# A change to a kernel

A Trainium2 kernel in raw Bass. Each change is traced through the code before it is run; then its result is given, and at the end why.

## The inputs

From the reference program:

~~~python
D_MODEL = 1024
BATCH = 1
SEQ = 1024
DEPTH = 1
D_FF = 2816
CONV_WIDTH = 1024
CONV_HEADS = 16
CONV_K = 3
SSM_WIDTH = 512
SSM_GROUP = 16
SSM_GROUPS = SSM_WIDTH // SSM_GROUP
SSM_STATE = 64
DT_MIN = 0.001
DT_MAX = 0.1
N_MOD = 9
EPS = 1e-6
IN_COLS = 3 * CONV_WIDTH + SSM_WIDTH + 2 * D_MODEL
kernel_name = "hybrid_shortconv_s5_macaron_block"
_drawn_inputs = setup_inputs
def setup_inputs(seed: int = 0) -> dict:
    key = jax.random.key(seed)
    ks = jax.random.split(key, 32)
    L, D, G, P, H = DEPTH, D_MODEL, SSM_GROUPS, SSM_STATE, SSM_GROUP
    nrm = lambda k, shape, s: jax.random.normal(k, shape, jnp.float32) * s
    gain = lambda k: 1.0 + 0.02 * jax.random.normal(k, (L, D), jnp.float32)
    a_im_base = jnp.pi * jnp.arange(P, dtype=jnp.float32)
    return {
        "x": nrm(ks[0], (BATCH, SEQ, D), 1.0),
        "c": nrm(ks[1], (BATCH, D), 1.0),
        "w_ada": nrm(ks[2], (L, D, N_MOD * D), 0.5 * D ** -0.5),
        "b_ada": nrm(ks[3], (L, N_MOD * D), 0.01),
        "g_ffn1": gain(ks[4]),
        "w1_a": nrm(ks[5], (L, D, D_FF), D ** -0.5),
        "w3_a": nrm(ks[6], (L, D, D_FF), D ** -0.5),
        "w2_a": nrm(ks[7], (L, D_FF, D), D_FF ** -0.5),
        "g_mix": gain(ks[8]),
        "w_in": nrm(ks[9], (L, D, IN_COLS), D ** -0.5),
        "conv_w": nrm(ks[10], (L, CONV_K, CONV_WIDTH), CONV_K ** -0.5),
        "w_conv_out": nrm(ks[11], (L, CONV_WIDTH, D), CONV_WIDTH ** -0.5),
        "a_re": -0.5 + nrm(ks[12], (L, G, P), 0.01),
        "a_im": a_im_base + nrm(ks[13], (L, G, P), 0.01),
        "b_re": nrm(ks[14], (L, G, P, H), (2.0 * H) ** -0.5),
        "b_im": nrm(ks[15], (L, G, P, H), (2.0 * H) ** -0.5),
        "c_re": nrm(ks[16], (L, G, H, P), P ** -0.5),
        "c_im": nrm(ks[17], (L, G, H, P), P ** -0.5),
        "log_dt": jax.random.uniform(ks[18], (L, G), jnp.float32,
                                     math.log(DT_MIN), math.log(DT_MAX)),
        "d_skip": nrm(ks[19], (L, SSM_WIDTH), 1.0),
        "w_glu": nrm(ks[20], (L, SSM_WIDTH, SSM_WIDTH), SSM_WIDTH ** -0.5),
        "w_ssm_out": nrm(ks[21], (L, SSM_WIDTH, D), SSM_WIDTH ** -0.5),
        "w_out": nrm(ks[22], (L, D, D), D ** -0.5),
        "g_ffn2": gain(ks[23]),
        "w1_b": nrm(ks[24], (L, D, D_FF), D ** -0.5),
        "w3_b": nrm(ks[25], (L, D, D_FF), D ** -0.5),
        "w2_b": nrm(ks[26], (L, D_FF, D), D_FF ** -0.5),
        "g_final": 1.0 + 0.02 * jax.random.normal(ks[27], (D,), jnp.float32),
    }
def setup_inputs(seed=0):
    import zlib
    import numpy as np
    out = dict(_drawn_inputs(seed))
    spreads = {}
    factors = {'b_ada': 5.455,
     'g_ffn1': 8.0,
     'g_mix': 8.0,
     'a_re': 64.0,
     'a_im': 64.0,
     'b_re': 64.0,
     'b_im': 64.0,
     'c_re': 64.0,
     'c_im': 64.0,
     'log_dt': 64.0,
     'w_glu': 25.608,
     'g_ffn2': 64.0,
     'g_final': 9.717,
     'd_skip': 8.0,
     'w_ssm_out': 7.726}
    for name, (base, spread) in spreads.items():
        noise = np.random.default_rng([zlib.crc32(name.encode()), seed]).standard_normal(out[name].shape)
        drawn = base * np.exp(spread * noise) if base else spread * noise
        out[name] = __import__('jax').numpy.asarray(drawn.astype(out[name].dtype))
    for name, factor in factors.items():
        out[name] = (out[name] * factor).astype(out[name].dtype)
    return out
~~~

## The kernel

This version passes the check below. Parts that the changes do not touch are left out, as marked.

~~~python
from contextlib import ExitStack
import concourse.bass as bass
from concourse import mybir
F32 = mybir.dt.float32
F32R = mybir.dt.float32r
ACT = mybir.ActivationFunctionType
ALU = mybir.AluOpType
P = 128
D = 1024
T = 1024
KD = D // P
HALF = T // 2
J = 8
# ... lines 14 to 19 stand in the diff
NT = G * H // P
LEVELS = 7
PAD = C // 2
NMOD = 9 * KD
# ... lines 24 to 27 left out
A_, B_, C_, D_ = range(4)
# ... lines 29 to 31 left out
        for n, (_, count) in enumerate(CHUNKS):
# ... lines 33 to 49 left out
class At:
    def __init__(self, slab, unit, g, h):
        self.slab, self.unit, self.g, self.h = slab, unit, g, h
def starts():
    at, slab, unit, g, h = {}, 0, [0, 0, 0, 0], 0, 0
    for name, slabs, units, gs, hs in phases():
        at[name] = At(slab, tuple(unit), g, h)
# ... lines 57 to 63 stand in the diff
    return j % 3 == 1
class Steps:
    def __init__(self, engine, semaphore):
        self.engine, self.semaphore, self.base, self.k = engine, semaphore, 0, 0
    def then(self, instruction):
        instruction.then_inc(self.semaphore, 1)
        self.k += 1
        self.engine.wait_ge(self.semaphore, self.base + self.k)
# ... lines 72 to 77 left out
def block_kernel(nc, a, out):
    at = starts()
    with ExitStack() as ctx:
# ... lines 81 to 86 left out
        KB = 1024
        rX, rH, rM, rA = region(32 * KB), region(64 * KB), region(64 * KB), region(16 * KB)
        rRaw, rW, rS = region(16 * KB), region(16 * KB), region(8 * KB)
        def sb(name, shape, offset, dt=F32):
            return nc.alloc_sbuf_tensor_at(name, shape, dt, offset=offset)
# ... lines 92 to 94 left out
        x_res = sb("x_res", [P, KD, T], rX)
        h_high = sb("h_high", [P, KD, T], rH, F32R)
        h_low = sb("h_low", [P, KD, T], rH + 32 * KB, F32R)
        g_high = sb("g_high", [P, KD, T], rM, F32R)
        g_low = sb("g_low", [P, KD, T], rM + 32 * KB, F32R)
        s0 = sb("s0", [P, T], rS)
        s1 = sb("s1", [P, T], rS + 4 * KB)
        stage = (s0, s1)
        x_rows = sb("x_rows", [P, J, D], rH)
# ... lines 104 to 109 stand in the diff
        u_all = sb("u_all", [P, NT, T], rM)
        y_all = sb("y_all", [P, NT, T], rM + 16 * KB)
        s_high = sb("s_high", [P, NT, T], rM + 32 * KB, F32R)
        s_low = sb("s_low", [P, NT, T], rM + 48 * KB, F32R)
        y_chunk = sb("y_chunk", [P, 8, C], rM + 32 * KB)
        c_rows = sb("c_rows", [H, 2, KP, P], rM + 36 * KB)
        ca = sb("ca", [P, 4, 2, 9, H], rX)
# ... lines 117 to 120 left out
        u_chunk = sb("u_chunk", [P, 8, C], rX + 25088)
# ... lines 122 to 133 left out
        def small(name, shape, dt=F32):
            size = 4
            for n in shape[1:]:
                size *= n
            return sb(name, shape, region((size + 31) // 32 * 32), dt)
        ident = small("ident", [P, P])
        ones = small("ones", [P, P])
        v_rows = small("v_rows", [P, P])
        e_rows = small("e_rows", [NT + KD, P])
        vt = small("vt", [P, P + NT + KD])
        cond = small("cond", [P, KD])
        mod = small("mod", [P, NMOD])
# ... lines 146 to 151 stand in the diff
        q = [sb(f"q{n}", [P, KP], rM + 52 * KB + 192 + 64 * n) for n in range(8)]
        b_in = sb("b_in", [P, 2, KP, H], rM + 53 * KB)
        pv = sb("pv", [P, 2, J, KP], rM + 55 * KB)
        tmp = sb("tmp", [P, 2, 4 * 9 * H], rM + 59 * KB)
        pw = sb("pw", [P, 2, 9, KP], rA + 9 * KB)
        lv = sb("lv", [P, LEVELS, 3, KP], rA + 9 * KB + 1152)
        b_bar = sb("b_bar", [P, 2, KP, H], rA + 9 * KB + 2496)
        c_mat = sb("c_mat", [P, 2, KP, H], rA + 9 * KB + 4544)
        assert top[0] <= nc.sbuf_usable_end, top[0]
        B_ADA, GN, CW, DS, GF = 8, (80, 88, 96), 104, P, P + NT
        SH, SC, GT = (0, 24, 48), (8, 32, 56), (16, 40, 64)
        unit = [ctx.enter_context(nc.psum_tensor(f"unit_{x}", [P, T], F32)) for x in "abcd"]
        x_kept = nc.dram_tensor("x_kept", (P, KD * T), F32).ap()
        u_kept = nc.dram_tensor("u_kept", (NT, P, T), F32).ap()
        y_kept = nc.dram_tensor("y_kept", (NT, P, T), F32).ap()
        sg_kept = nc.dram_tensor("sg_kept", (16, P, T), F32).ap()
        def sem(name):
            return ctx.enter_context(nc.semaphore(name))
# ... lines 170 to 174 left out
        unit_free = [sem(f"unit_free_{x}") for x in "abcd"]
        rows_loaded = sem("rows_loaded")
        x_loaded = [sem(f"x_loaded{j}") for j in range(J)]
# ... lines 178 to 181 left out
        setup_full = sem("setup_full")
        vt_ready = sem("vt_ready")
        cond_ready = sem("cond_ready")
# ... lines 185 to 192 stand in the diff
        h_ready = sem("h_ready")
        g_split = sem("g_split")
        g_ready = sem("g_ready")
# ... lines 196 to 202 stand in the diff
        ssm_full = sem("ssm_full")
        u_loaded = sem("u_loaded")
        toep_loaded = sem("toep_loaded")
# ... lines 206 to 228 left out
        def _(sp):
# ... lines 230 to 255 left out
            def ffn(name, w1, w3, w2, with_ada):
# ... lines 257 to 259 left out
                for n, (f0, count) in enumerate(CHUNKS):
                    here = at[f"{name}.up{n}"].slab
                    many = (4, 3, 0)[n] if with_ada else 0
                    def up(i, e0=0):
# ... lines 264 to 266 left out
                        if many:
                            first, turn0 = ((16, 0), (48, 8))[n]
# ... lines 269 to 319 left out
        def _(pool):
# ... lines 321 to 343 left out
        def _(pe):
            def take(u, uses):
                if not (isinstance(uses, int) and uses == 0):
                    pe.wait_ge(unit_free[u], uses)
            def product(u, slot, high, low, kts, ready=None, row=None, s=None):
                for k in range(kts):
# ... lines 350 to 356 left out
                    for part, (w, x) in enumerate(((wh, high), (wh, low), (wl, high))):
                        for half in range(2):
                            t = slice(512 * half, 512 * half + 512)
                            last = pe.matmul(unit[u][:, t], w, x[:, k, t], start=(k == 0 and part == 0),
# ... lines 361 to 364 left out
            def all_used(s, last):
                last.then_inc(slab_used, 1)
                pe.wait_ge(slab_used, s + 1)
                pe.sem_inc(slab_half, 1)
            def slab(s, slot, u, uses, high, low, kts, ready=None):
                pe.wait_ge(slab_split, 2 * s + 1)
                take(u, uses)
                last = product(u, slot, high, low, kts, ready=ready, s=s)
                if kts > KD // 2:
                    last.then_inc(slab_used, 1)
                else:
                    all_used(s, last)
# ... lines 377 to 379 left out
            pe.transpose(unit[A_][:, P:P + NT + KD], e_rows[:, :], ident[0:NT + KD, 0:NT + KD]).then_inc(setup_full, 1)
            for j in range(J):
# ... lines 382 to 384 left out
                for m in range(KD):
                    last = pe.transpose(unit[u][:, m * P:(m + 1) * P], x_rows[:, j, m * P:(m + 1) * P], ident[:, :])
                last.then_inc(setup_full, 1)
            def ada_tiles(w, count, u):
                for t in range(count):
                    last = pe.matmul(unit[u][:, t:t + 1], w[:, t * P:(t + 1) * P], ones[:, 0:1], start=True, stop=True)
                last.then_inc(ada_full, 1)
            def statistics(n, uses):
                take(A_, uses)
# ... lines 394 to 401 stand in the diff
                        pe.wait_ge(sq_done, 2 * KD * n + 2 * (KD - 1) + half + 1)
# ... lines 403 to 409 stand in the diff
                    take(u, uses[u])
                for half in range(2):
                    t = slice(HALF * half, HALF * half + HALF)
                    for k in range(KD):
# ... lines 414 to 416 left out
                        for u in (A_, B_):
                            wh, wl = w_high[:, u, k, :], w_low[:, u, k, :]
                            for part, (w, x) in enumerate(((wh, h_high), (wh, h_low), (wl, h_high))):
                                last = pe.matmul(unit[u][:, t], w, x[:, k, t], start=(k == 0 and part == 0),
                                                 stop=(k == KD - 1 and part == 2))
                            if half == 1 and k == KD // 2 - 1:
                                last.then_inc(slab_half, 1)
                            if half == 1 and k == KD - 1:
                                last.then_inc(slab_used, 1)
# ... lines 426 to 443 left out
            def back(m, i, e):
                pe.wait_ge(y_gained, m + 1)
                take(e, ends.unit[e] + i)
                for j in range(J):
                    last = pe.transpose(unit[e][:, j * P:(j + 1) * P], y_gain[:, e, j * P:(j + 1) * P], ident[:, :])
                last.then_inc(out_full, 1)
# ... lines 450 to 458 left out
            def ffn(name, with_ada):
                for n, (_, count) in enumerate(CHUNKS):
# ... lines 461 to 469 left out
                    else:
                        with pe.Fori(0, KD // 2) as i:
                            down(f"{name}.down{n}", count, i)
            ffn("ffn1", True)
# ... lines 474 to 481 stand in the diff
                for k in range(KP):
# ... lines 483 to 488 stand in the diff
                    slab(here.slab + 4 * t + q_, q_ % 2, q_ % 2, here.unit[q_ % 2] + 2 * t + q_ // 2, h_high, h_low, KD)
                pe.wait_ge(ba_ready, t + 1)
                take(D_, here.unit[D_] + 2 * t)
                take(C_, here.unit[C_] + 2 * t)
                for kk in range(4):
                    for part in range(2):
                        col = (2 * kk + part) * P
                        last = pe.transpose(unit[C_][:, col:col + P],
                                            ba[:, kk, part, :, :].rearrange("p j h -> p (j h)"), ident[:, :])
                last.then_inc(ssm_full, 1)
                for g2 in range(2):
                    rows = slice(NS * g2, NS * g2 + NS)
                    for kk in range(4):
                        col = (4 * g2 + kk) * P
                        for part in range(2):
                            last = pe.matmul(unit[D_][0:H, col:col + P], b_now[rows, kk, part, :],
                                             ca[rows, kk, part, 0:8, :].rearrange("p d h -> p (d h)"),
                                             start=(part == 0), stop=(part == 1))
                last.then_inc(ssm_full, 1)
                pe.wait_ge(unit_free[C_], here.unit[C_] + 2 * t + 1)
                pe.wait_ge(u_loaded, 128 * (t + 1))
                for g2 in range(2):
                    for kk in range(4):
                        for part in range(2):
                            col = (2 * kk + part) * P
                            last = pe.matmul(unit[C_][NS * g2:NS * g2 + NS, col:col + P],
# ... lines 515 to 523 left out
                for g2 in range(2):
                    rows = slice(NS * g2, NS * g2 + NS)
                    for kk in range(4):
                        dst = unit[D_][:, (4 * g2 + kk) * P:(4 * g2 + kk + 1) * P]
                        pe.matmul(dst, toep[:, 4 * g2 + kk, :], u_chunk[:, 2 * kk + g2, :], start=True, stop=False)
                        for part in range(2):
                            last = pe.matmul(dst, ca[rows, kk, part, 1:9, :].rearrange("p d h -> p (d h)"),
# ... lines 531 to 548 left out
            with pe.Fori(0, 2) as i:
                for e in range(2):
                    pe.wait_ge(slab_split, 2 * (here.slab + 2 * i + e) + 2)
                    for half in range(2):
                        u = 2 * e + half
                        take(u, here.unit[u] + i)
                        last = product(u, e, s_high, s_low, NT, ready=(s_ready, NT), row=lambda k: 2 * k + half)
# ... lines 556 to 564 left out
            pe.wait_ge(acc_done, ACC[3] + 2 * (KD - 1))
            pe.wait_ge(sq_done, 8 * KD)
            take(C_, ends.unit[C_])
            for j in range(J):
                t = slice(j * P, (j + 1) * P)
                pe.matmul(unit[C_][:, j:j + 1], s1[:, t], ones[:, 0:1], start=True, stop=False)
                last = pe.matmul(unit[C_][:, j:j + 1], s0[:, t], ones[:, 0:1], start=False, stop=True)
            last.then_inc(stat_full, 1)
        @block.scalar
        def _(act):
            own = Steps(act, act_step)
            act.wait_ge(vt_ready, 1)
# ... lines 577 to 608 stand in the diff
            norm(0, 0)
            def up(name, n):
                here = at[f"{name}.up{n}"]
                with act.Fori(0, CHUNKS[n][1]) as i:
                    act.wait_ge(slab_used, here.slab + 2 * i + 1)
                    act.activation(s0[:, :], unit[A_][:, :], ACT.Silu).then_inc(unit_free[A_], 1)
                    act.wait_ge(unit_free[B_], here.unit[B_] + i + 1)
                    act.activation(g_high[:, i, :], s1[:, :], ACT.Copy).then_inc(g_split, 1)
            def down_squares(n):
                with act.Fori(0, KD) as m:
                    for half in range(2):
                        act.wait_ge(x_final, 2 * KD * (n - 1) + 2 * m + half + 1)
# ... lines 621 to 640 stand in the diff
            act.activation(q[3][:, :], q[0][:, :], ACT.Exp).then_inc(trig_act, 1)
# ... lines 642 to 660 stand in the diff
                    if not first or q_ >= 2:
                        act.wait_ge(sg_saved[q_ % 2], 16 * (2 * t + q_ // 2))
                    act.activation(stage[q_ % 2][:, :], unit[q_ % 2][:, :], ACT.Sigmoid).then_inc(unit_free[q_ % 2], 1)
                    act.wait_ge(unit_free[q_ % 2], here.unit[q_ % 2] + 2 * t + q_ // 2 + 1)
                    act.dma_start(sg_kept.rearrange("(t q) p n -> q t p n", q=4)[q_][t], stage[q_ % 2][:, :]).then_inc(sg_saved[q_ % 2], 16)
                act.wait_ge(ssm_full, 2 + 4 * t)
                act.activation(xt[:, :, :, :].rearrange("p a b n -> p (a b n)"), unit[C_][:, :], ACT.Copy).then_inc(unit_free[C_], 1)
                act.wait_ge(ssm_full, 3 + 4 * t)
                act.activation(k_rows[:, :, :].rearrange("h g n -> h (g n)"), unit[D_][0:H, :], ACT.Copy).then_inc(unit_free[D_], 1)
# ... lines 670 to 672 left out
                for j in range(J):
                    act.dma_start(toep[H * j:H * j + H, :, H * j:P], k_rows[:, :, 0:P - H * j]).then_inc(toep_loaded, 16)
# ... lines 675 to 677 left out
                act.wait_ge(ssm_full, 5 + 4 * t)
                act.activation(y_chunk[:, :, :].rearrange("p g c -> p (g c)"), unit[D_][:, :], ACT.Copy).then_inc(unit_free[D_], 1)
                act.wait_ge(unit_free[D_], here.unit[D_] + 2 * t + 2)
                y_dst = y_kept.rearrange("t (k g h) (i c) -> i g t h k c", g=2, h=H, i=J)
                for i in range(J):
                    for g2 in range(2):
                        act.dma_start(y_dst[i][g2][t], y_chunk[H * i:H * i + H, 4 * g2:4 * g2 + 4, :]).then_inc(y_saved, 16)
                if not last:
                    load_u(t + 1)
# ... lines 687 to 693 stand in the diff
            gates(NT - 1, last=True)
            for t in range(NT):
                act.wait_ge(s_sum, t + 1)
                own.then(act.activation(u_all[:, t, :], u_all[:, t, :], ACT.Gelu_apprx_tanh))
                act.activation(s_high[:, t, :], u_all[:, t, :], ACT.Copy).then_inc(s_split, 1)
            def conv_in(name):
                here = at[name]
                with act.Fori(0, 4) as m:
                    act.wait_ge(slab_used, here.slab + 3 * m + 1)
                    act.wait_ge(unit_free[B_], here.unit[B_] + m)
                    act.activation(s0[:, :], unit[A_][:, :], ACT.Copy).then_inc(unit_free[A_], 1)
# ... lines 705 to 708 left out
            for t in range(NT):
                act.wait_ge(slab_used, here.slab + t + 1)
                if t >= 2:
                    act.wait_ge(gated, t - 1)
                else:
                    act.wait_ge(unit_free[B_], here.unit[B_])
                act.activation(stage[t % 2][:, :], unit[t][:, :], ACT.Sigmoid).then_inc(unit_free[t], 1)
            for t in range(NT):
                act.wait_ge(gated, t + 1)
                act.activation(s_high[:, t, :], u_all[:, t, :], ACT.Copy).then_inc(s_split, 1)
# ... lines 719 to 722 left out
            act.wait_ge(unit_free[B_], here.unit[B_])
            act.wait_ge(unit_free[C_], here.unit[C_])
            sg_load(0, 0)
            sg_load(1, 1)
            act.wait_ge(slab_used, here.slab)
            with act.Fori(0, 2) as i:
                for u in range(4):
                    m = 4 * i + u
                    act.activation(h_high[:, m, :], za[:, m, :], ACT.Copy).then_inc(h_split, 1)
# ... lines 732 to 735 left out
            with nc.allow_non_contiguous_dma(reason="rows of 4 KiB"):
                def conv_out(i, more):
                    for e in range(2):
# ... lines 739 to 742 left out
                        act.wait_ge(merged_done, m + 1)
                        act.activation(g_high[:, m, :], merged[:, :], ACT.Copy).then_inc(g_split, 1)
                        act.dma_start(x_res[:, m, :], x_tiles[m]).then_inc(x_back, 16)
# ... lines 746 to 751 stand in the diff
                up("ffn2", n)
            here, ends = at["ffn2.down2"], at["end"]
            with act.Fori(0, KD // 2) as i:
                for e in range(2):
                    m = 2 * i + e
                    for half in range(2):
                        act.wait_ge(x_final, 4 * KD + 2 * m + half + 1)
                        square(m, half, ACC[3] + 2 * m + half - 1)
# ... lines 760 to 766 stand in the diff
            for j in range(J):
                if by_act(j):
                    act.activation(o_out[:, j, :], o_rows[:, j, :], ACT.Copy, scale=rms[:, j:j + 1]).then_inc(o_final_act, 1)
        @block.vector
        def _(dve):
            own = Steps(dve, dve_step)
            mul, add, sub = ALU.mult, ALU.add, ALU.subtract
            dve.wait_ge(setup_full, 1)
# ... lines 775 to 793 stand in the diff
                own.then(dve.reciprocal(rstd[n][:, t], s0[:, t]))
# ... lines 795 to 801 stand in the diff
                        dve.wait_ge(loaded[k], 16)
                    by = cond[:, k:k + 1]
                    if k == 0:
                        last = dve.tensor_scalar(dst[:, 0:count], src[:, k, 0:count], by, None, mul)
                    else:
                        last = dve.scalar_tensor_tensor(out=dst[:, 0:count], in0=src[:, k, 0:count], scalar=by,
                                                        in1=dst[:, 0:count], op0=mul, op1=add)
                    if k < KD - 1:
                        own.then(last)
# ... lines 811 to 823 stand in the diff
                    t = slice(HALF * half, HALF * half + HALF)
                    if step >= 4:
                        dve.wait_ge(h_ready, h0 + step - 3)
                    dve.tensor_tensor(xr[n][:, step % 4, :], x_res[:, m, t], rstd[n][:, t], mul).then_inc(xr_done, 1)
                def low(step):
                    half, m = divmod(step, KD)
                    t = slice(HALF * half, HALF * half + HALF)
                    dve.wait_ge(h_split, h0 + step + 1)
                    dve.tensor_tensor(h_low[:, m, t], xr[n][:, step % 4, :], h_high[:, m, t].bitcast(F32),
                                      sub).then_inc(h_ready, 1)
                if n > 0:
                    root(n, 0)
                    dve.wait_ge(root_done, 2 * n + 2)
                    dve.sem_inc(unit_free[A_], 1)
# ... lines 838 to 845 stand in the diff
                        scaled(step + ahead)
                dve.wait_ge(h_ready, h0 + 2 * KD)
            norm(0, 0)
            def up(name, n, with_ada):
                here = at[f"{name}.up{n}"]
                with_ada = with_ada and n < 2
                with dve.Fori(0, CHUNKS[n][1]) as i:
                    if with_ada:
                        first, many = ((16, 4), (48, 3))[n]
                        own.enter(i, KD - 1)
# ... lines 856 to 862 stand in the diff
                            add).then_inc(unit_free[C_], 1)
                    dve.wait_ge(unit_free[A_], here.unit[A_] + i + 1)
                    dve.wait_ge(slab_used, here.slab + 2 * i + 2)
                    dve.tensor_tensor(s1[:, :], s0[:, :], unit[B_][:, :], mul).then_inc(unit_free[B_], 1)
                    dve.wait_ge(g_split, here.g + i + 1)
                    dve.tensor_tensor(g_low[:, i, :], s1[:, :], g_high[:, i, :].bitcast(F32), sub).then_inc(g_ready, 1)
# ... lines 869 to 871 left out
            def down(name, g, n=None):
                here = at[name]
                def tile(m, i, e):
                    dve.wait_ge(slab_used, here.slab + m + 1)
                    if n is None:
                        dve.scalar_tensor_tensor(out=x_res[:, m, :], in0=unit[C_ + e][:, :], scalar=column(g, m),
                                                 in1=x_res[:, m, :], op0=mul, op1=add).then_inc(unit_free[C_ + e], 1)
                        return
                    for half in range(2):
                        t = slice(HALF * half, HALF * half + HALF)
                        dve.scalar_tensor_tensor(out=x_res[:, m, t], in0=unit[C_ + e][:, t], scalar=column(g, m),
                                                 in1=x_res[:, m, t], op0=mul, op1=add).then_inc(x_final, 1)
                    dve.wait_ge(x_final, 2 * KD * (n - 1) + 2 * m + 2)
                    dve.sem_inc(unit_free[C_ + e], 1)
# ... lines 886 to 915 left out
            dve.wait_ge(unit_free[C_], at["ffn1.down0"].unit[C_])
# ... lines 917 to 919 left out
            dve.wait_ge(unit_free[C_], at["ffn1.down1"].unit[C_])
            own.then(derive_scale(1))
            own.then(derive_scale(2))
            own.then(half_gate(2, 1))
# ... lines 924 to 930 stand in the diff
            Q = [x[:, :] for x in q]
            def tt(out_, x, y, op):
                own.then(dve.tensor_tensor(out_, x, y, op))
            def ts(out_, x, c0, c1, op0, op1=None):
                if op1 is None:
                    own.then(dve.tensor_scalar(out_, x, c0, None, op0))
# ... lines 937 to 939 left out
            dve.tensor_tensor(Q[0], lr, dt_[:, :], mul).then_inc(trig, 1)
# ... lines 941 to 948 left out
            dve.tensor_scalar(Q[2], Q[6], -1.0, PI / 2, mul, add).then_inc(trig, 1)
# ... lines 950 to 1003 left out
            def batch(t):
# ... lines 1005 to 1038 left out
                for pair in range(2):
                    for l in range(LEVELS):
                        src, dst = ((sc_a, sc_b), (sc_b, sc_a))[l % 2]
                        off = 1 << l
                        now, then = slice(PAD, PAD + C), slice(PAD - off, PAD + C - off)
# ... lines 1044 to 1094 left out
            for t in range(NT):
                dve.wait_ge(unit_free[t], here.unit[t] + 1)
                dve.tensor_tensor(u_all[:, t, :], u_all[:, t, :], stage[t % 2][:, :], mul).then_inc(gated, 1)
# ... lines 1098 to 1101 left out
            with dve.Fori(0, 2) as i:
                for u in range(4):
                    m = 4 * i + u
                    dve.wait_ge(h_split, here.h + m + 1)
                    dve.tensor_tensor(h_low[:, m, :], za[:, m, :], h_high[:, m, :].bitcast(F32), sub).then_inc(h_ready, 1)
                    dve.wait_ge(h_ready, here.h + m + 1)
                    dve.wait_ge(slab_used, here.slab + 2 * i + u // 2 + 1)
# ... lines 1109 to 1111 left out
            with dve.Fori(0, KD // 2) as i:
                for e in range(2):
                    m = 2 * i + e
                    dve.wait_ge(slab_used, here.slab + m + 1)
                    dve.wait_ge(sg_loaded[e], 16 * (4 + i + 1))
                    dve.tensor_tensor(merged[:, :], stage[e][:, :], unit[e][:, :], mul).then_inc(unit_free[e], 1)
                    dve.wait_ge(unit_free[e], here.unit[e] + i + 1)
                    dve.tensor_tensor(merged[:, :], merged[:, :], mb[:, m, :], add).then_inc(merged_done, 1)
                    dve.wait_ge(g_split, here.g + m + 1)
# ... lines 1121 to 1134 stand in the diff
            dve.wait_ge(rms_ready, 1)
            dve.wait_ge(unit_free[A_], at["end"].unit[A_] + 4)
            dve.wait_ge(unit_free[B_], at["end"].unit[B_] + 4)
            for j in range(J):
# ... lines 1139 to 1158 left out
~~~

## The check

Each version is built for the chip and then run in the instruction-level simulator with its race detector on. The run must end, and the outputs must be finite and agree with the reference within bounds. A version can fail by a data race, a semaphore race, a deadlock, NaN or inf, wrong values, a read of memory that it has not written, or a refusal by the build. The simulator fills memory that was never written with NaN and refuses most reads of bytes that still belong to an earlier tile.

## Change 1, to the kernel above

~~~diff
--- before.py
+++ after.py
@@ -14,6 +14,7 @@
 C = T // J
 FF = 2816
 FT = FF // P
+FIRST_MOD = ((0, 2), (2, KD))
 CHUNKS = ((0, 8), (8, 8), (16, 6))
 G, H, NS = 32, 16, 64
 KP = G // 2
@@ -57,7 +58,7 @@
         slab, g, h = slab + slabs, g + gs, h + hs
         unit = [a + b for a, b in zip(unit, units)]
     return at
-ACC = (0, 2 * KD, 4 * KD - 2, 6 * KD - 4)
+ACC = {n: 2 * n + 2 * (KD - 1) * (n - 1) for n in (1, 2, 3)}
 def column(ap, m):
     return ap.rearrange("p (m o) -> p m o", o=1)[:, m, :]
 def by_act(j):
@@ -104,6 +105,7 @@
         ada_first = sb("ada_first", [P, KD, 16 * P], rM)
         ada_first_sum = sb("ada_first_sum", [P, 16 * P], rH + 32 * KB)
         ada_raw = sb("ada_raw", [P, KD, 4 * P], rA)
+        sq = sb("sq", [P, 4, HALF], rA)
         rstd = [sb(f"rstd{n}", [P, T], where) for n, where in enumerate((rM, rA, rA))]
         xr = [sb(f"xr{n}", [P, 4, HALF], where + 4 * KB)
               for n, where in enumerate((rM, rA, rA))]
@@ -146,6 +148,7 @@
         scale = [small(f"scale{n}", [P, KD]) for n in range(3)]
         gate = [small(f"gate{n}", [P, KD]) for n in (0, 2)]
         eps = small("eps", [P, 1])
+        table = small("table", [P, 1])
         ada_sum = small("ada_sum", [P, 4 * P])
         lam = sb("lam", [P, 2, KP], rM + 52 * KB)
         dt_ = sb("dt_", [P, KP], rM + 52 * KB + 128)
@@ -185,8 +188,10 @@
         ada_full = sem("ada_full")
         x_final = sem("x_final")
         sq_done = sem("sq_done")
+        sq_used = sem("sq_used")
         acc_done = sem("acc_done")
         stat_full = sem("stat_full")
+        mod_done = sem("mod_done")
         root_done = sem("root_done")
         xr_done = sem("xr_done")
         h_split = sem("h_split")
@@ -196,7 +201,7 @@
         x_kept_done = sem("x_kept_done")
         lam_loaded = sem("lam_loaded")
         b_loaded = sem("b_loaded")
-        u_kept_done = sem("u_kept_done")
+        u_kept_done = [sem("u_kept_done0"), sem("u_kept_done1")]
         trig = sem("trig")
         trig_act = sem("trig_act")
         ba_ready = sem("ba_ready")
@@ -394,8 +399,10 @@
                 for half in range(2):
                     t = slice(HALF * half, HALF * half + HALF)
                     if n == 0:
-                        pe.wait_ge(acc_done, KD * (half + 1))
-                        pe.matmul(unit[A_][:, t], ones[:, :], s1[:, t], start=True, stop=True).then_inc(stat_full, 1)
+                        for m in range(KD):
+                            pe.wait_ge(sq_done, KD * half + m + 1)
+                            pe.matmul(unit[A_][:, t], ones[:, :], sq[:, m % 4, :], start=(m == 0),
+                                      stop=(m == KD - 1)).then_inc(sq_used, 1)
                     else:
                         pe.wait_ge(acc_done, ACC[n] + 2 * (KD - 2) + half + 1)
                         pe.matmul(unit[A_][:, t], ones[:, :], s1[:, t], start=True, stop=False)
@@ -403,7 +410,12 @@
                         pe.matmul(unit[A_][:, t], ones[:, :], s0[:, t], start=False, stop=True).then_inc(stat_full, 1)
             statistics(0, 1)
             pe.wait_ge(ada_summed, 1)
-            ada_tiles(ada_first_sum, 16, B_)
+            take(B_, 0)
+            for part, (k0, k1) in enumerate(FIRST_MOD):
+                for t in [*range(k0, k1), *range(KD + k0, KD + k1)]:
+                    last = pe.matmul(unit[B_][:, HALF * part + t:HALF * part + t + 1],
+                                     ada_first_sum[:, t * P:(t + 1) * P], ones[:, 0:1], start=True, stop=True)
+                last.then_inc(ada_full, 1)
             def first_pair(s, uses, h0):
                 pe.wait_ge(slab_split, 2 * s + 3)
                 for u in (A_, B_):
@@ -474,8 +486,6 @@
             statistics(1, at["norm1"].unit[A_])
             here = at["u"]
             first_pair(here.slab, here.unit, here.h - 2 * KD)
-            for t in range(2, NT):
-                slab(here.slab + t, t % 2, t % 2, here.unit[t % 2] + t // 2, h_high, h_low, KD)
             pe.wait_ge(b_loaded, 16 * 4)
             take(C_, here.unit[C_])
             for part in range(2):
@@ -483,6 +493,8 @@
                     col = (part * KP + k) * H
                     last = pe.transpose(unit[C_][:, col:col + H], c_rows[:, part, k, :], ident[0:H, 0:H])
             last.then_inc(ssm_full, 1)
+            for t in range(2, NT):
+                slab(here.slab + t, t % 2, t % 2, here.unit[t % 2] + t // 2, h_high, h_low, KD)
             here = at["gates"]
             def gates(t):
                 def gate_slab(q_):
@@ -577,32 +589,57 @@
             act.activation(cond[:, :], vt[:, 0:KD], ACT.Silu).then_inc(cond_ready, 1)
             def square(m, half, added):
                 t = slice(HALF * half, HALF * half + HALF)
-                if added is not None:
-                    act.wait_ge(acc_done, added)
+                act.wait_ge(acc_done, added)
                 act.activation(s0[:, t], x_res[:, m, t], ACT.Square).then_inc(sq_done, 1)
+            def load_sqrt():
+                return act.activation(table[:, :], eps[:, :], ACT.Sqrt)
             for half in range(2):
+                t = slice(HALF * half, HALF * half + HALF)
                 for j in (4 * half + 1, 4 * half + 3):
                     act.wait_ge(setup_full, 2 + j)
                     act.activation(x_res[:, :, j * C:(j + 1) * C], unit[D_][:, :].rearrange("p (m c) -> p m c", c=C),
                                    ACT.Copy).then_inc(unit_free[D_], 1)
+                if half == 0:
+                    own.then(load_sqrt())
                 act.wait_ge(unit_free[C_], 2 * half + 2)
                 act.wait_ge(unit_free[D_], 2 * half + 2)
-                square(0, half, KD * half if half else None)
-                with act.Fori(1, KD) as m:
-                    square(m, half, KD * half + m)
+                for m in range(KD):
+                    if KD * half + m >= 4:
+                        act.wait_ge(sq_used, KD * half + m - 3)
+                    act.activation(sq[:, m % 4, :], x_res[:, m, t], ACT.Square).then_inc(sq_done, 1)
+            def load_parameters():
+                def as_states(ap):
+                    return ap.rearrange("(k g) p -> (g p) k", g=2)
+                with nc.allow_non_contiguous_dma(reason="small parameter tables"):
+                    act.dma_start(lam[:, 0, :], as_states(a["a_re"][0])).then_inc(lam_loaded, 16)
+                    act.dma_start(lam[:, 1, :], as_states(a["a_im"][0])).then_inc(lam_loaded, 16)
+                    for g2 in range(2):
+                        per = a["log_dt"][0].rearrange("(k g) -> g k", g=2)[g2:g2 + 1, :]
+                        act.dma_start(dt_[NS * g2:NS * g2 + NS, :], per.to_broadcast([NS, KP])).then_inc(lam_loaded, 16)
+                    for part, (b, c) in enumerate((("b_re", "c_re"), ("b_im", "c_im"))):
+                        act.dma_start(b_in[:, part, :, :], a[b][0].rearrange("(k g) p h -> (g p) k h", g=2)).then_inc(b_loaded, 16)
+                        act.dma_start(c_rows[:, part, :, :].rearrange("h k (g p) -> h (k g) p", g=2),
+                                      a[c][0].rearrange("g h p -> h g p")).then_inc(b_loaded, 16)
             def norm(n, h0):
                 for half in range(2):
                     t = slice(HALF * half, HALF * half + HALF)
-                    act.wait_ge(stat_full, 2 * n + half + 1)
+                    if n == 0:
+                        act.wait_ge(sq_used, KD * (half + 1))
+                    else:
+                        act.wait_ge(stat_full, 2 * (n - 1) + half + 1)
                     act.activation(s0[:, t], unit[A_][:, t], ACT.Sqrt, bias=eps[:, 0:1],
                                    scale=1.0 / D).then_inc(root_done, 1)
                 if n == 1:
+                    load_parameters()
                     act.dma_start(x_kept, x_res[:, :, :].rearrange("p k t -> p (k t)")).then_inc(x_kept_done, 16)
                 for step in range(2 * KD):
                     half, m = divmod(step, KD)
                     t = slice(HALF * half, HALF * half + HALF)
                     tile = xr[n][:, step % 4, :]
                     act.wait_ge(xr_done, 2 * KD * n + step + 1)
+                    for part, (k0, _) in enumerate(FIRST_MOD):
+                        if n == 0 and step == k0:
+                            act.wait_ge(mod_done, part + 1)
                     own.then(act.activation(tile, tile, ACT.Identity, scale=scale[n][:, m:m + 1],
                                             bias=mod[:, SH[n] + m:SH[n] + m + 1]))
                     act.activation(h_high[:, m, t], tile, ACT.Copy).then_inc(h_split, 1)
@@ -621,20 +658,9 @@
                         square(m, half, ACC[n] + 2 * m + half - 1)
             for n in range(3):
                 up("ffn1", n)
+            own.then(load_sqrt())
             down_squares(1)
             norm(1, at["norm1"].h)
-            def as_states(ap):
-                return ap.rearrange("(k g) p -> (g p) k", g=2)
-            with nc.allow_non_contiguous_dma(reason="small parameter tables"):
-                act.dma_start(lam[:, 0, :], as_states(a["a_re"][0])).then_inc(lam_loaded, 16)
-                act.dma_start(lam[:, 1, :], as_states(a["a_im"][0])).then_inc(lam_loaded, 16)
-                for g2 in range(2):
-                    per = a["log_dt"][0].rearrange("(k g) -> g k", g=2)[g2:g2 + 1, :]
-                    act.dma_start(dt_[NS * g2:NS * g2 + NS, :], per.to_broadcast([NS, KP])).then_inc(lam_loaded, 16)
-                for part, (b, c) in enumerate((("b_re", "c_re"), ("b_im", "c_im"))):
-                    act.dma_start(b_in[:, part, :, :], a[b][0].rearrange("(k g) p h -> (g p) k h", g=2)).then_inc(b_loaded, 16)
-                    act.dma_start(c_rows[:, part, :, :].rearrange("h k (g p) -> h (k g) p", g=2),
-                                  a[c][0].rearrange("g h p -> h g p")).then_inc(b_loaded, 16)
             act.wait_ge(lam_loaded, 64)
             act.activation(dt_[:, :], dt_[:, :], ACT.Exp).then_inc(trig_act, 1)
             act.wait_ge(trig, 1)
@@ -642,19 +668,25 @@
             act.wait_ge(trig, 2)
             act.activation(q[4][:, :], q[1][:, :], ACT.Sin).then_inc(trig_act, 1)
             act.activation(q[5][:, :], q[2][:, :], ACT.Sin).then_inc(trig_act, 1)
+            def load_u(t):
+                if isinstance(t, int) and t == 0:
+                    act.wait_ge(u_kept_done[0], 16)
+                else:
+                    act.wait_ge(ssm_full, 1 + 4 * t)
+                u_src = u_kept.rearrange("t (g h) (j c) -> j t h g c", h=H, j=J)
+                for j in range(J):
+                    act.dma_start(u_chunk[H * j:H * j + H, :, :], u_src[j][t]).then_inc(u_loaded, 16)
             here = at["u"]
             for t in range(NT):
                 act.wait_ge(slab_used, here.slab + t + 1)
                 act.activation(u_all[:, t, :], unit[t % 2][:, :], ACT.Copy).then_inc(unit_free[t % 2], 1)
                 act.wait_ge(unit_free[t % 2], here.unit[t % 2] + t // 2 + 1)
-                act.dma_start(u_kept[t], u_all[:, t, :]).then_inc(u_kept_done, 16)
-            act.wait_ge(u_kept_done, 16 * NT)
+                act.dma_start(u_kept[t], u_all[:, t, :]).then_inc(u_kept_done[min(t, 1)], 16)
+                if t == 1:
+                    act.wait_ge(x_kept_done, 16)
+                    load_u(0)
+            act.wait_ge(u_kept_done[1], 16 * (NT - 1))
             here = at["gates"]
-            def load_u(t):
-                act.wait_ge(ssm_full, 1 + 4 * t)
-                u_src = u_kept.rearrange("t (g h) (j c) -> j t h g c", h=H, j=J)
-                for j in range(J):
-                    act.dma_start(u_chunk[H * j:H * j + H, :, :], u_src[j][t]).then_inc(u_loaded, 16)
             def gates(t, first=False, last=False):
                 def gate_slab(q_):
                     act.wait_ge(slab_used, here.slab + 4 * t + q_ + 1)
@@ -687,7 +719,6 @@
                 gate_slab(3)
                 act.wait_ge(y_saved, 256 * (t + 1))
                 act.dma_start(y_all[:, t, :], y_kept[t]).then_inc(y_loaded, 16)
-            load_u(0)
             gates(0, first=True)
             with act.Fori(1, NT - 1) as t:
                 gates(t)
@@ -746,6 +777,7 @@
                 with act.Fori(0, KD // 2 - 1) as i:
                     conv_out(i, True)
                 conv_out(KD // 2 - 1, False)
+            own.then(load_sqrt())
             down_squares(2)
             norm(2, at["norm2"].h)
             for n in range(3):
@@ -760,7 +792,7 @@
                 act.wait_ge(out_full, 2 * i + 1)
                 act.activation(o_rows[:, :, :].rearrange("p j (m n) -> p m j n", n=P)[:, 2 * i, :, :],
                                unit[A_][:, :].rearrange("p (j n) -> p j n", n=P), ACT.Copy).then_inc(unit_free[A_], 1)
-            act.wait_ge(stat_full, 7)
+            act.wait_ge(stat_full, 5)
             act.activation(rms[:, :], unit[C_][:, 0:J], ACT.Sqrt, bias=eps[:, 0:1], scale=1.0 / D).then_inc(root_done, 1)
             act.wait_ge(unit_free[B_], ends.unit[B_] + 4)
             act.wait_ge(rms_ready, 1)
@@ -775,19 +807,19 @@
             dve.tensor_copy(vt[:, :], unit[A_][:, 0:P + NT + KD]).then_inc(vt_ready, 1)
             dve.wait_ge(vt_ready, 1)
             dve.sem_inc(unit_free[A_], 1)
+            for j in range(0, J, 2):
+                dve.wait_ge(setup_full, 2 + j)
+                dve.tensor_copy(x_res[:, :, j * C:(j + 1) * C],
+                                unit[C_][:, :].rearrange("p (m c) -> p m c", c=C)).then_inc(unit_free[C_], 1)
             def accumulate(half, squared, count):
                 t = slice(HALF * half, HALF * half + HALF)
                 dve.wait_ge(sq_done, squared + 1)
                 dve.tensor_tensor(s1[:, t], s1[:, t], s0[:, t], add).then_inc(acc_done, 1)
                 dve.wait_ge(acc_done, count + 1)
-            own.then(dve.memset(s1[:, :], 0.0))
-            for half in range(2):
-                for j in (4 * half, 4 * half + 2):
-                    dve.wait_ge(setup_full, 2 + j)
-                    dve.tensor_copy(x_res[:, :, j * C:(j + 1) * C],
-                                    unit[C_][:, :].rearrange("p (m c) -> p m c", c=C)).then_inc(unit_free[C_], 1)
-                with dve.Fori(0, KD) as m:
-                    accumulate(half, KD * half + m, KD * half + m)
+            def clear_sums(n):
+                for half in range(2):
+                    dve.memset(s1[:, HALF * half:HALF * half + HALF], 0.0).then_inc(acc_done, 1)
+                dve.wait_ge(acc_done, ACC[n])
             def root(n, half):
                 t = slice(HALF * half, HALF * half + HALF)
                 dve.wait_ge(root_done, 2 * n + half + 1)
@@ -795,7 +827,7 @@
             def ada_columns(dst, src, count, loaded=None):
                 for k in range(KD):
                     if loaded is not None:
-                        if k == KD - 2:
+                        if k == KD - 3:
                             root(0, 0)
                             root(0, 1)
                             dve.sem_inc(unit_free[A_], 1)
@@ -811,13 +843,18 @@
                 last.then_inc(ada_summed, 1)
             dve.wait_ge(cond_ready, 1)
             ada_columns(ada_first_sum, ada_first, 16 * P, ada_loaded)
-            dve.wait_ge(ada_full, 1)
-            dve.tensor_tensor(mod[:, 0:16], unit[B_][:, 0:16], vt[:, B_ADA:B_ADA + 16], add).then_inc(unit_free[B_], 1)
-            dve.wait_ge(unit_free[B_], 1)
-            def derive_scale(n):
-                return dve.scalar_tensor_tensor(out=scale[n][:, :], in0=mod[:, SC[n]:SC[n] + KD], scalar=1.0,
-                                                in1=vt[:, GN[n]:GN[n] + KD], op0=add, op1=mul)
-            own.then(derive_scale(0))
+            def derive_scale(n, k0=0, k1=KD):
+                return dve.scalar_tensor_tensor(out=scale[n][:, k0:k1], in0=mod[:, SC[n] + k0:SC[n] + k1], scalar=1.0,
+                                                in1=vt[:, GN[n] + k0:GN[n] + k1], op0=add, op1=mul)
+            def first_mod(part):
+                k0, k1 = FIRST_MOD[part]
+                dve.wait_ge(ada_full, part + 1)
+                for first in (SH[0], SC[0]):
+                    a0, a1 = first + k0, first + k1
+                    own.then(dve.tensor_tensor(mod[:, a0:a1], unit[B_][:, HALF * part + a0:HALF * part + a1],
+                                               vt[:, B_ADA + a0:B_ADA + a1], add))
+                derive_scale(0, k0, k1).then_inc(mod_done, 1)
+                dve.wait_ge(mod_done, part + 1)
             def norm(n, h0):
                 def scaled(step):
                     half, m = divmod(step, KD)
@@ -838,8 +875,13 @@
                 ahead = 3
                 for step in range(ahead):
                     scaled(step)
+                if n == 0:
+                    first_mod(0)
                 for step in range(2 * KD):
                     low(step)
+                    if step == 1 and n == 0:
+                        first_mod(1)
+                        dve.sem_inc(unit_free[B_], 1)
                     if step + ahead == KD and n > 0:
                         root(n, 1)
                     if step + ahead < 2 * KD:
@@ -856,7 +898,7 @@
                         dve.wait_ge(ada_more, 16 * (8 * n + i + 1))
                         ada_columns(ada_sum, ada_raw, many * P)
                         cols = slice(first, first + 8 * many)
-                        dve.wait_ge(ada_full, 8 * n + i + 2)
+                        dve.wait_ge(ada_full, 8 * n + i + 3)
                         dve.tensor_tensor(
                             mod[:, cols].rearrange("p (i t) -> p i t", t=many)[:, i, :], unit[C_][:, 0:many],
                             vt[:, B_ADA + first:B_ADA + first + 8 * many].rearrange("p (i t) -> p i t", t=many)[:, i, :],
@@ -924,7 +966,7 @@
             down("ffn1.down1", gate[0][:, :])
             up("ffn1", 2, False)
             dve.wait_ge(g_ready, at["ffn1.down2"].g)
-            own.then(dve.memset(s1[:, :], 0.0))
+            clear_sums(1)
             down("ffn1.down2", gate[0][:, :], 1)
             norm(1, at["norm1"].h)
             lr, li = lam[:, 0, :], lam[:, 1, :]
@@ -1121,14 +1163,14 @@
                     dve.tensor_tensor(g_low[:, m, :], merged[:, :], g_high[:, m, :].bitcast(F32), sub).then_inc(g_ready, 1)
                     dve.wait_ge(g_ready, here.g + m + 1)
             dve.wait_ge(x_back, 16 * KD)
-            own.then(dve.memset(s1[:, :], 0.0))
+            clear_sums(2)
             down("w_out", mod[:, GT[1]:GT[1] + KD], 2)
             norm(2, at["norm2"].h)
             for n in range(3):
                 up("ffn2", n, False)
                 if n == 2:
                     dve.wait_ge(g_ready, at["end"].g)
-                    own.then(dve.memset(s1[:, :], 0.0))
+                    clear_sums(3)
                 down(f"ffn2.down{n}", gate[1][:, :], 3 if n == 2 else None)
             dve.wait_ge(root_done, 7)
             dve.reciprocal(rms[:, :], rms[:, :]).then_inc(rms_ready, 1)
~~~

### Trace

1. The diff, in order.
- `FIRST_MOD = ((0, 2), (2, KD))` is new, and `ACC` becomes a dict for n = 1, 2, 3.
- `sq` [P, 4, HALF] at rA shares bytes with `ada_raw`, `rstd1` and `xr1`. `table` [P, 1] is new.
- Semaphores `sq_used` and `mod_done` are new, and `u_kept_done` becomes a pair.
- PE `statistics(0)` reads `sq[:, m % 4, :]` and increments `sq_used`. The first modulation goes into two banks of unit B.
- PE moves the `c_rows` transposes ahead of u slabs 2 and 3.
- ACT adds `load_sqrt`, a square loop over four slots with waits on `sq_used`, `load_parameters` inside norm 1, `mod_done` waits and an earlier `load_u(0)`.
- The `stat_full` thresholds drop by 2.
- DVE hoists its four even-j copies, adds `clear_sums` and `first_mod`, moves `root` to k = KD-3 and raises the `ada_full` waits by 1.

2. `ACC`. The values are n=1: 2, n=2: 4+14 = 18, n=3: 6+28 = 34. `clear_sums(n)` adds 2 to `acc_done` and waits for `ACC[n]`. Clear 1 brings 2, and the remaining square sums of a norm are 2*(KD-1) = 14 by the spacing of the constants, giving 16. Clear 2 then brings 18, and clear 3 brings 34. The counts agree.

3. `stat_full`. Norm 0 no longer increments it. Norm 1 gives 1 and 2, norm 2 gives 3 and 4, and the end gives 5. ACT waits for `2 * (n - 1) + half + 1`, which is 1, 2, 3, 4, and then for 5. These agree.

4. Split modulation. Part 0 writes columns 0, 1, 8, 9 of unit B, in its first 2 KiB bank. Part 1 writes 512 + {2..7, 10..15}, in the second bank. The Trainium skill's PSUM page says that two engines in one bank and quadrant at once are an error; here DVE reads bank 0 while PE may write bank 1. Is part 0's first read ordered? `dve.wait_ge(ada_full, 1)` follows the last part 0 matmul, and part 1 waits for 2. The later waits become `8 * n + i + 3`, first 3, matching one extra increment. ACT meets `mod_done` at steps 0 and 2, before it reads `scale[0]` and `mod` of those columns. `unit_free[B_]` still gets one increment. This place holds.

5. The four-slot square loop, ACT against PE. ACT's program order in half 0 is:
- copies of unit D for j = 1 and 3, each with `.then_inc(unit_free[D_], 1)`;
- `own.then(load_sqrt())`;
- `act.wait_ge(unit_free[C_], 2)` and `act.wait_ge(unit_free[D_], 2)`;
- squares m = 0..7, with `if KD * half + m >= 4: act.wait_ge(sq_used, KD * half + m - 3)`.
Trips m = 0..3 have no wait. Trip m = 4 waits for `sq_used` >= 1, and m = 7 waits for 4. The copies for j = 5 and 7 stand in the half 1 trip, behind all of these.

6. Who raises `sq_used`? Only `pe.matmul(unit[A_][:, t], ones[:, :], sq[:, m % 4, :], ...).then_inc(sq_used, 1)` inside `statistics`, for n == 0. Its call `statistics(0, 1)` stands after the whole `for j in range(J)` loop of transposes, and even the definition of `statistics` stands after that loop. PE therefore has to pass j = 0..7 before its first `sq_used` increment.

7. Can PE pass all eight without ACT's half 1? Each trip writes a whole unit: `unit[u][:, m * P:(m + 1) * P]` for m = 0..7 is 1024 columns. The readers fix the units: DVE copies unit C for j = 0, 2, 4, 6 and ACT copies unit D for j = 1, 3, 5, 7. The lines that choose u and wait, 382 to 384, are left out, but the reuse itself is visible. On unit D:
- j = 1 finds it unused;
- j = 3 needs ACT's copy of j = 1;
- j = 5 needs the copy of j = 3, which makes `unit_free[D_]` = 2, reached before the squares;
- j = 7 needs the copy of j = 5, which makes `unit_free[D_]` = 3.
On unit C, DVE now copies all four in a row, so it never blocks PE.

8. The cycle with numbers. ACT stops at half 0, m = 4: it needs `sq_used` = 1 and has 0. PE stops before the j = 7 transposes: it needs `unit_free[D_]` = 3 and has 2. The third increment is ACT's j = 5 copy, behind the stopped wait on ACT's own stream. The first `sq_used` is behind j = 7 on PE's stream. Could another engine release either? DVE's printed `sem_inc` lines touch units A, B and C + e in the down tiles, all later. DVE itself ends its hoisted copies and reaches `root(0, 0)` at k = 5, waiting for `root_done`, which ACT never produces. Nothing breaks the cycle.

9. Did the earlier version have this dependence? Its half 0 squares waited only for `acc_done` from DVE, which added them up without PE. ACT could thus reach the j = 5 copy while PE stood at j = 7. The new edge from squares to PE is what closes the circle. If the unseen lines had no wait at j = 7, the overwrite of unit D would be unordered with ACT's copy of j = 5, in the earlier version too, and that version passes the race detector. A wait there is therefore required.

10. Remaining places, briefly. `sq` takes 8 KiB at rA, and `ada_raw` lands there later; `ada_summed` first rises after `root(0, 1)`, which follows `sq_used` = 16, though the load's own wait is left out. `load_sqrt` reads `eps` earlier than before, and the line that writes `eps` is left out too. `load_u(0)` waits for `u_kept_done[0]` = 16 and for `x_kept_done` before writing over `x_res`. `u_kept_done[1]` gets three increments of 16, matching `16 * (NT - 1)` = 48.

11. Weighing. The cycle of step 8 comes in the first phase of the kernel, and holds on every schedule since both streams run in order. The expected outcome is that ACT waits for the first reduced square while PE waits for ACT to empty unit D, so the run never ends.

Verdict before the run: it deadlocks (chance of passing: 4 in 100).

### Result

The version deadlocked.

~~~text
DeadlockException: Deadlock detected!
simulate(): machine quiescent with 32 timeline(s) still parked — deadlock:
  core 0 I-1219: parked on SemWait { wait: SyncWait { sync_type: semaphore, id: 106, ant_name: Some("slab_half"), wait_mode: sem_ge_imm, wait_value: Some(1), wait_reg: None }, receive_overhead_ns: 35 }
  core 0 I-1392: parked on SemWait { wait: SyncWait { sync_type: semaphore, id: 111, ant_name: Some("unit_free_d"), wait_mode: sem_ge_imm, wait_value: Some(3), wait_reg: None }, receive_overhead_ns: 29 }
[cut]
~~~

## Trying a fix

Step 8 of the trace found this cycle. The message's `unit_free_d` wait for 3 matches PE before the j = 7 transposes. ACT's j = 5 copy must supply that third increment, but it stands behind the `sq_used` waits. The repair must place it ahead of them.

~~~diff
--- before.py
+++ after.py
@@ -594,12 +594,11 @@
             def load_sqrt():
                 return act.activation(table[:, :], eps[:, :], ACT.Sqrt)
+            for j in range(1, J, 2):
+                act.wait_ge(setup_full, 2 + j)
+                act.activation(x_res[:, :, j * C:(j + 1) * C], unit[D_][:, :].rearrange("p (m c) -> p m c", c=C),
+                               ACT.Copy).then_inc(unit_free[D_], 1)
+            own.then(load_sqrt())
             for half in range(2):
                 t = slice(HALF * half, HALF * half + HALF)
-                for j in (4 * half + 1, 4 * half + 3):
-                    act.wait_ge(setup_full, 2 + j)
-                    act.activation(x_res[:, :, j * C:(j + 1) * C], unit[D_][:, :].rearrange("p (m c) -> p m c", c=C),
-                                   ACT.Copy).then_inc(unit_free[D_], 1)
-                if half == 0:
-                    own.then(load_sqrt())
                 act.wait_ge(unit_free[C_], 2 * half + 2)
                 act.wait_ge(unit_free[D_], 2 * half + 2)
~~~

ACT now empties unit D four times before its first `sq_used` wait, so PE can finish all transposes and reach `statistics(0, 1)`. The third and fourth `unit_free[D_]` increments follow the first two through PE's transposes, so the wait for 2 stays ordered. The counts stay unchanged. Risks left are faults the deadlock hid: the left-out wait of the `ada_raw` load over `sq`, and the earlier parameter loads. These seem likely to hold. Chance of passing: 77 in 100.

The patched version failed with a data race.

~~~text
RaceCondition: Single-core race (core 0)
WRITE(h_low_54) without proper synchronization with prior op READ(ada_first_sum_61) which is PE instruction #87, but this WRITE is only synchronized with PE instructions through #86.
Prior Instruction I-1438 :  PE Matmult out=[dt.float32@unit_b_set+514:[[1024, 128], [1, 1]]] in=[dt.float32@ones_95_set:[[128, 128], [1, 1]], dt.float32@ada_first_sum_61_set+256:[[2048, 128], [1, 128]]] start_tensor_calc=True stop_tensor_calc=True tile_size=(128, 128) tile_position=(0, 0) 
Current Instruction I-6608 : DVE TensorTensor wait:S[h_split]>=1 out=[dt.float32r@h_low_54_set:[[8192, 128], [1, 512]]] in=[dt.float32@xr0_67_set:[[2048, 128], [1, 512]], dt.float32@h_high_53_set:[[8192, 128], [1, 512]]] op=AluOpType.subtract  update:S[h_ready]++1
~~~

### A second try, on top of the first

The run shows that the first fault is gone: the transposes finish, and a fault that the deadlock hid now shows. DVE's first `h_low` write lacks order against PE's read of `ada_first_sum` at columns 256 on, which is t = 2, the first matmul of part 1, with output at `unit_b` column 514. Both tensors start at `rH + 32 * KB`. `low(0)` writes `h_low` columns 0 to 511 and `low(1)` writes 1024 to 1535, the bytes of t = 0 to 3 and 8 to 11. Before the loop DVE runs `first_mod(0)`, which waits only for `ada_full` 1; the wait for 2 sits in `first_mod(1)`, after `low(1)`. The split of the modulation set this off. DVE must see `ada_full` 2 before `low(0)`. A wait there needs no new space, while moving the sum could meet left-out tensors.

~~~diff
--- before.py
+++ after.py
@@ -877,4 +877,5 @@
                 if n == 0:
                     first_mod(0)
+                    dve.wait_ge(ada_full, 2)
                 for step in range(2 * KD):
                     low(step)
~~~

`ada_full` 2 comes with PE's last part 1 matmul, so every read of `ada_first_sum` precedes `low(0)`. PE needs only `ada_summed` and its earlier work to get there, so no cycle forms, and ACT can still begin step 0 on `mod_done` 1. The wait in `first_mod(1)` is then already met. The remaining risk is a further hidden fault: the `ada_raw` load over `sq`, or the earlier parameter and `load_u(0)` transfers. Their printed counts and orders agree. Chance of passing: 80 in 100.

The patched version passed the check.

The run confirms both orders in the simulator; the patched version was not run on a chip. The patch cures both faults. It gives up half 0 squares ahead of ACT's copies of j = 5 and 7, and the overlap of `low(0)` and `low(1)` with part 1's matmuls. Try 1's order through PE's waits guessed at left-out lines. Its "must place it ahead of them" is too strict: PE's half 0 statistics placed before the j = 7 transposes would break the cycle too, though no run tried that. Try 2's "Their printed counts and orders agree" is false for `ada_raw`: the wait of its load is left out.

## Why change 1 failed

The first rule comes from the code: each engine's stream runs its waits in order, so an increment that stands behind a wait that is never met never comes. Before the change, once the copies of j = 0 to 3 were done, half 0's squares waited only for DVE's sums, which needed nothing from PE's statistics.

The second rule: where two tiles share bytes, a write of the later tile must be ordered, directly or through other engines, after the last read of the earlier tile on those bytes. Before the change one `dve.wait_ge(ada_full, 1)` ahead of `norm(0, 0)` stood for all 16 column tiles of `ada_first_sum`. The split left that wait covering part 0 alone.

A chip would hang on the first fault too: the Trainium skill's page on debugging hangs lists unsatisfiable semaphore waits as a cause.

The trace in hindsight. The forecast was right. Steps 5 to 8 decided it, and the message confirms the count that step 7 inferred although lines 382 to 384 were left out.

Step 4 is false in "This place holds". It followed the PSUM banks and the counts, but not the bytes that `ada_first_sum` shares with `h_low`. Part 1's matmuls may still read tiles 2, 3, 10 and 11 when `low(0)` and `low(1)` overwrite them. The first try's run reported that race, and the patched version waits for `ada_full` 2 before `low(0)`.

Step 8's "all later" is not exact: the `dve.sem_inc(unit_free[A_], 1)` after `vt_ready` comes before the hoisted copies; it releases unit A only, so the cycle stands. Step 9's "waited only for `acc_done`" is not exact either: the waits for 2 on `unit_free[C_]` and `unit_free[D_]` stood before the squares in the earlier version too, and its first square had no `acc_done` wait. Neither needs PE to pass j = 7, so the comparison stands. Step 10's doubt about `eps` is settled for the patched version, where the first `load_sqrt` stands after all four ACT copies.

To carry over. When a producer loop gains a wait on its consumer, check that the consumer can reach its first increment while the producer stands there, with the later buffer releases on the producer's stream still undone. When a reduction's wait is split in two, check what overwrites its source between the two waits.
